# A change to a kernel

A Trainium2 kernel in Tile for eight cores. Each change is traced through the code before it is run; then its result is given, and at the end why.

## The inputs

From the reference program:

~~~python
D_MODEL = 2048
BATCH = 1
SEQ = 512
DEPTH = 1
HEAD_DIM = 128
N_HEADS = D_MODEL // HEAD_DIM
N_HEADS_A = N_HEADS // 2
N_HEADS_B = N_HEADS - N_HEADS_A
WIDTH_A = N_HEADS_A * HEAD_DIM
WIDTH_B = N_HEADS_B * HEAD_DIM
DIL_CONFIGS = ((128, 1), (512, 4), (2048, 16))
DIL_BLOCK = 128
NSA_KV_GROUPS = 2
NSA_HPG = N_HEADS_B // NSA_KV_GROUPS
KV_WIDTH_B = NSA_KV_GROUPS * HEAD_DIM
CMP_BLOCK = 32
CMP_STRIDE = 16
CMP_HIDDEN = 2 * HEAD_DIM
SEL_BLOCK = 64
SEL_TOP_N = 16
SEL_FORCED_LOCAL = 2
SEL_Q_CHUNK = 64
FORCE_BONUS = 1.0e3
WIN_SIZE = 512
WIN_BLOCK = 128
N_GATES = 3
FFN_HIDDEN = -(-(8 * D_MODEL) // (3 * 256)) * 256
RMS_EPS = 1e-6
NEG_INF = -1e30
COL_SIZES = (WIDTH_A, WIDTH_A, WIDTH_A,
             WIDTH_B,
             KV_WIDTH_B, KV_WIDTH_B,
             KV_WIDTH_B, KV_WIDTH_B,
             KV_WIDTH_B, KV_WIDTH_B,
             N_HEADS_B * N_GATES)
P_IN = sum(COL_SIZES)
kernel_name = "hybrid_dilated_nsa_swiglu_block"
def setup_float32(seed: int = 0) -> dict:
    key = jax.random.key(0)
    ks = jax.random.split(key, 20)
    f32 = jnp.float32
    nrm = lambda k, shape, fan_in: jax.random.normal(k, shape, f32) * (fan_in ** -0.5)
    gain = lambda k, shape: 1.0 + 0.02 * jax.random.normal(k, shape, f32)
    return {
        "x": jax.random.normal(ks[0], (BATCH, SEQ, D_MODEL), f32),
        "norm1_g": gain(ks[1], (DEPTH, D_MODEL)),
        "w_in": nrm(ks[2], (DEPTH, D_MODEL, P_IN), D_MODEL),
        "cmp_pe_k": 0.1 * jax.random.normal(ks[3], (DEPTH, CMP_BLOCK, HEAD_DIM), f32),
        "cmp_w1_k": nrm(ks[4], (DEPTH, CMP_BLOCK * HEAD_DIM, CMP_HIDDEN), CMP_BLOCK * HEAD_DIM),
        "cmp_w2_k": nrm(ks[5], (DEPTH, CMP_HIDDEN, HEAD_DIM), CMP_HIDDEN),
        "cmp_pe_v": 0.1 * jax.random.normal(ks[6], (DEPTH, CMP_BLOCK, HEAD_DIM), f32),
        "cmp_w1_v": nrm(ks[7], (DEPTH, CMP_BLOCK * HEAD_DIM, CMP_HIDDEN), CMP_BLOCK * HEAD_DIM),
        "cmp_w2_v": nrm(ks[8], (DEPTH, CMP_HIDDEN, HEAD_DIM), CMP_HIDDEN),
        "grp_norm_a": gain(ks[9], (DEPTH, WIDTH_A)),
        "grp_norm_b": gain(ks[10], (DEPTH, WIDTH_B)),
        "w_out": nrm(ks[11], (DEPTH, WIDTH_A + WIDTH_B, D_MODEL), WIDTH_A + WIDTH_B),
        "norm2_g": gain(ks[12], (DEPTH, D_MODEL)),
        "w_gate": nrm(ks[13], (DEPTH, D_MODEL, FFN_HIDDEN), D_MODEL),
        "w_up": nrm(ks[14], (DEPTH, D_MODEL, FFN_HIDDEN), D_MODEL),
        "w_down": nrm(ks[15], (DEPTH, FFN_HIDDEN, D_MODEL), FFN_HIDDEN),
        "final_g": gain(ks[16], (D_MODEL,)),
    }
def setup_float32(seed=0):
    import zlib
    import numpy as np
    out = dict(_drawn_inputs(seed))
    spreads = {}
    factors = {'norm1_g': 2.71,
     'cmp_pe_k': 8.0,
     'grp_norm_a': 15.389,
     'grp_norm_b': 15.802,
     'norm2_g': 5.2,
     'final_g': 8.433,
     'cmp_pe_v': 3.109}
    for name, (base, spread) in spreads.items():
        noise = np.random.default_rng([zlib.crc32(name.encode()), seed]).standard_normal(out[name].shape)
        drawn = base * np.exp(spread * noise) if base else spread * noise
        out[name] = __import__('jax').numpy.asarray(drawn.astype(out[name].dtype))
    for name, factor in factors.items():
        out[name] = (out[name] * factor).astype(out[name].dtype)
    return out
def setup_inputs():
    return {k: jnp.asarray(v).astype(jnp.bfloat16) for k, v in setup_float32(0).items()}
~~~

## The kernel

This version passes the check below.

~~~python
import numpy as np
import concourse.bass as bass
from concourse import mybir
from concourse.libnrt import (
    PhysicalAddress,
    get_dma_mask_from_physical,
    logical_to_physical_core_id,
)
BF = mybir.dt.bfloat16
F32 = mybir.dt.float32
ACTF = mybir.ActivationFunctionType
ALU = mybir.AluOpType
AX = mybir.AxisListType
S, D, HD = 512, 2048, 128
FF = 5632
FC = FF // 8
NODE = 128
NEG = -1e30
EPS = 1e-6
SCALE = 1.0 / float(np.sqrt(128.0))
C8 = ("core_a", "core_b", "hbm")
def input_shard_spec():
    return {
        "w_gate": (None, None, C8),
        "w_up": (None, None, C8),
        "w_down": (None, C8, None),
        "w_out": (None, None, C8),
        "norm2_g": (None, C8),
        "grp_norm_a": (None, C8),
        "grp_norm_b": (None, C8),
    }
def _tables():
    i = np.arange(1, 17, dtype=np.float64)
    slopes = np.exp2(-8.0 * i / 16).astype(np.float32).astype(np.float64)
    sa, sb = slopes[0::2], slopes[1::2]
    p = np.arange(128)[:, None]
    j = np.arange(512)[None, :]
    d = p + 384 - j
    mult = ((d >= 0) & (d <= 128)).astype(int) + ((d >= 0) & (d % 4 == 0)) + ((d >= 0) & (d % 16 == 0))
    lnm = np.where(mult > 0, np.log(np.maximum(mult, 1)), 0.0)
    t = np.arange(512).reshape(4, 128).T[:, :, None]
    c = np.arange(31)[None, None, :]
    rel = t - (16 * c + 31)
    out = np.zeros((8, 128, 1024 + 124), np.float32)
    for r in range(8):
        out[r, :, 0:512] = np.where(mult > 0, -sa[r] * d + lnm, NEG)
        out[r, :, 512:1024] = np.where(d >= 0, -sb[r] * d, NEG)
        out[r, :, 1024:] = np.where(rel >= 0, -sb[r] * rel, NEG).reshape(128, 124)
    return out
def _plan(node_parity, dests, count):
    phys_of = [logical_to_physical_core_id(lg, node_parity, trn_type="TRN2") for lg in range(NODE)]
    progs = {}
    for lg, ps in enumerate(phys_of):
        taken, writes = 0, []
        for rank in dests(lg % 8):
            pd = phys_of[lg - lg % 8 + rank]
            free = get_dma_mask_from_physical(ps, pd) & ~taken
            mine = [e for e in range(16) if free >> e & 1][:count]
            assert len(mine) == count
            eng = sum(1 << e for e in mine)
            taken |= eng
            writes.append((pd, eng))
        progs[ps] = (lg % 8, writes)
    return progs
def _group(rank):
    return [rank - rank % 4 + i for i in range(4)]
def _send(tc, cc, sem, dests, count, pieces_of_rank):
    plans = {}
    for arm in tc.SwitchCoreId([mybir.EngineType.Pool], n=4 * NODE):
        par = arm.node_id_4 & 1
        if par not in plans:
            plans[par] = _plan(par, dests, count)
        rank, writes = plans[par][arm.pa.phys]
        trs = []
        for pd, eng in writes:
            pa = PhysicalAddress.from_phys(pd)
            pieces = [
                ([src], [bass.Dst(dst, rid=pa.rid, pnc=pa.pnc, write_sem=sem.sem)])
                for src, dst in pieces_of_rank(rank)
            ]
            trs.append(bass.RemoteDMATransfer(dma_engine_mask=eng, pieces=pieces))
        cc.remote_dma_fused(trs)
def _group_send(tc, cc, sem, pieces_of_rank):
    _send(tc, cc, sem, _group, 4, pieces_of_rank)
def _pair_send(tc, cc, sem, flip, pieces_of_rank):
    _send(tc, cc, sem, lambda rank: [rank ^ flip], 8, pieces_of_rank)
def kernel(tc, ins, outs):
    nc = tc.nc
    out = outs[0]
    pid = nc.partition_id()
    r4 = pid % 4
    G8 = [list(range(8))]
    v, s, g, te = nc.vector, nc.scalar, nc.gpsimd, nc.tensor
    tabs_d = nc.inline_tensor(_tables(), "biastabs")
    ident_d = nc.inline_tensor(np.eye(128, dtype=np.float32), "ident32")
    bo = (np.kron(np.eye(16), np.ones((8, 8))) / D).astype(np.float32)
    sel8_d = nc.inline_tensor(np.tile(np.eye(8, dtype=np.float32), (1, 16)), "sel8")
    blk_d = nc.inline_tensor(bo, "blockones")
    with (
        tc.sbuf_pool(name="cst", bufs=1) as cst,
        tc.sbuf_pool(name="ovl", bufs=1) as ovl,
        tc.sbuf_pool(name="wk", bufs=3) as wk,
        tc.sbuf_pool(name="wp", bufs=8) as wp,
        tc.sbuf_pool(name="wn", bufs=5) as wn,
        tc.psum_pool(name="pmm", bufs=2) as pmm,
        tc.psum_pool(name="psc", bufs=2) as psc,
        tc.psum_pool(name="ptp", bufs=2) as ptp,
        tc.psum_pool(name="pac", bufs=2) as pac,
    ):
        T = lambda name, shape, dt=BF: cst.tile(shape, dt, name=name)
        O = lambda name, shape, off, dt=BF: ovl.tile(shape, dt, name=name, offset=off)
        xt = [O(f"xt{i}", [128, 1024], 40960 + 2048 * i) for i in range(4)]
        ident = T("ident", [128, 128], F32)
        identb = T("identb", [128, 128])
        ones32 = T("ones32", [128, 128], F32)
        vec1, vecs = T("vec1", [8, 128]), T("vecs", [128, 128])
        wkv, wqb, wka, wqa, wva = [O(nm, [128, 8, 256], 4096 * i) for i, nm in enumerate(("wkv", "wqb", "wka", "wqa", "wva"))]
        wvs = O("wvs", [128, 8, 134], 20480)
        tabs = T("tabs", [128, 1148], F32)
        w1k, w1v = O("w1k", [128, 8, 256], 57344), O("w1v", [128, 8, 256], 61440)
        w2k, w2v = T("w2k", [128, 2, 128]), T("w2v", [128, 2, 128])
        wo = T("wo", [128, 16, 256])
        wga = [O("wga0", [128, 4, 768], 40960)] + [T(f"wga{i}", [128, 4, 768]) for i in range(1, 4)]
        wgb = [O("wgb0", [128, 4, 640], 47104)] + [T(f"wgb{i}", [128, 4, 640]) for i in (1, 2)] + [O("wgb3", [128, 4, 640], 71680)]
        wdn = O("wdn", [128, 6, D], 0)
        xown = T("xown", [128, 4, 256])
        gf = O("gf", [128, 256], 64768)
        gf8 = O("gf8", [8, 256], 63488)
        sel8 = O("sel8", [8, 128], 64000, F32)
        sel8b = O("sel8b", [8, 128], 64512)
        blk = T("blk", [128, 128], F32)
        x2 = ins["x"][0]
        w_in = ins["w_in"][0].rearrange("(k p) c -> p k c", p=128)
        sy = nc.sync
        flow = []
        def ld(dst, src, depth=4):
            inst = sy.dma_start(out=dst, in_=src)
            if len(flow) >= depth:
                tc.add_manual_dep(
                    inst.ins,
                    flow[-depth].ins.name,
                    mybir.DependencyInfo(mybir.DependencyClass.Sync, mybir.DependencyReason.DATA),
                    reason="bounded prefetch queue",
                )
            flow.append(inst)
        hi3 = (r4 + 1) // 4
        m1, m4 = pid % 2, pid // 4
        bsel = (m1 + m4) % 2
        r2 = r4 // 2
        pr = pid // 2
        def wcol(dst, off, n, step=8):
            for k in range(0, 8, step):
                ld(dst[:, k : k + step, :], w_in[:, bass.ds(bsel * 8 + k, step), bass.ds(off, n)])
        def ldx(i):
            ld(xt[i][:], x2[128 * i : 128 * i + 128, bass.ds(bsel * 1024, 1024)])
        ldx(0)
        s.dma_start(out=ident[:], in_=ident_d[:, :])
        g.memset(vecs[:], 0.0)
        ld(vec1[:], ins["norm1_g"][0].rearrange("(k p) -> k p", p=128)[bass.ds(bsel * 8, 8), :])
        for i in range(1, 4):
            ldx(i)
        s.dma_start(out=vecs[0:2, :], in_=ins["norm2_g"][0].rearrange("(k p) -> k p", p=128))
        s.dma_start(out=vecs[2:3, :], in_=ins["grp_norm_a"][0:1, :])
        s.dma_start(out=vecs[3:4, :], in_=ins["grp_norm_b"][0:1, :])
        s.dma_start(out=vecs[32:64, :], in_=ins["cmp_pe_k"][0])
        s.dma_start(out=vecs[64:96, :], in_=ins["cmp_pe_v"][0])
        wcol(wkv, r4 * 256 + hi3 * 256 + 4096, 256, 4)
        wcol(wqb, pr * 256 + 3072, 256, 4)
        wcol(wvs[:, :, 0:128], r2 * 512 + m4 * 128 + 4864, 128)
        wcol(wvs[:, :, 128:134], pr * 6 + 5632, 6)
        wcol(wka, pr * 256 + 1024, 256, 4)
        ld(tabs[:, 512:1148], tabs_d[bass.ds(pid, 1), :, 512:1148].squeeze(0))
        wcol(wqa, pr * 256, 256, 4)
        wcol(wva, pr * 256 + 2048, 256, 4)
        for w1, nm in ((w1k, "cmp_w1_k"), (w1v, "cmp_w1_v")):
            w1d = ins[nm][0].rearrange("(l p) c -> p l c", p=128)
            for l in (0, 4):
                ld(w1[:, l : l + 4, :], w1d[:, bass.ds(r4 * 8 + l, 4), :], 3)
        ld(tabs[:, 0:512], tabs_d[bass.ds(pid, 1), :, 0:512].squeeze(0), 3)
        for w2, nm in ((w2k, "cmp_w2_k"), (w2v, "cmp_w2_v")):
            ld(w2[:], ins[nm][0].rearrange("(j p) c -> p j c", p=128), 3)
        wov = ins["w_out"][0].rearrange("(k p) c -> p k c", p=128)
        for k in (8, 12, 0, 4):
            ld(wo[:, k : k + 4, :], wov[:, k : k + 4, :], 3)
        ld(xown[:], x2.rearrange("(i p) c -> p i c", p=128)[:, :, bass.ds(pid * 256, 256)], 3)
        ld(blk[:], blk_d[:, :])
        gfv = ins["final_g"].rearrange("(f n) -> f n", f=8)
        ld(gf8[:], gfv)
        ld(sel8[:], sel8_d[:, :])
        def late_loads():
            wgv = ins["w_gate"][0].rearrange("(k p) c -> p k c", p=128)
            wuv = ins["w_up"][0].rearrange("(k p) c -> p k c", p=128)
            for k in range(0, 16, 2):
                w, m = wga[k // 4], k % 4
                ld(w[:, m : m + 2, 0:384], wgv[:, k : k + 2, 0:384], 3)
                ld(w[:, m : m + 2, 384:768], wuv[:, k : k + 2, 0:384], 3)
            for q in range(4):
                ks = slice(4 * q, 4 * q + 4)
                ld(wgb[q][:, :, 0:320], wgv[:, ks, 384:704], 2)
                ld(wgb[q][:, :, 320:384], wuv[:, ks, 640:704], 2)
                ld(wgb[q][:, :, 384:640], wuv[:, ks, 384:640], 2)
            wdv = ins["w_down"][0]
            for j in range(5):
                for c in range(0, D, 1024):
                    ld(wdn[:, j, c : c + 1024], wdv[128 * j : 128 * j + 128, c : c + 1024], 2)
            ld(wdn[0:64, 5, :], wdv[640:704, :], 2)
        v.tensor_copy(identb[:], ident[:])
        v.memset(ones32[:], 1.0)
        mhalf = T("mhalf", [128, 8], F32)
        v.memset(mhalf[:], -0.5)
        onesb = T("onesb", [128, 4])
        v.memset(onesb[:], 0.0)
        v.memset(onesb[:, 0:1], 1.0)
        v.memset(onesb[:, 3:4], 1.0)
        sel16 = T("sel16", [16, 2])
        v.tensor_copy(sel16[:, :], ident[0:16, 0:16].rearrange("p (r a) -> p a r", a=2)[:, :, 0])
        for r in range(1, 8):
            v.tensor_tensor(sel16[:], sel16[:], ident[0:16, 2 * r : 2 * r + 2], op=ALU.add)
        vps = ptp.tile([128, 1024], BF, tag="tp")
        te.transpose(vps[:, 0:8], vec1[:], identb[0:8, 0:8])
        g1c = T("g1c", [128, 8], F32)
        v.tensor_copy(g1c[:], vps[:, 0:8])
        vc = T("vc", [128, 128], F32)
        kT = [T(f"kT{t}", [128, 528]) for t in range(4)]
        vS, vW = T("vS", [128, 4, 128]), T("vW", [128, 4, 128])
        hpr = T("hpr", [128, 4, 124], F32)
        oall = [[T(f"oall{h}{a}", [128, 8, 256]) for a in range(2)] for h in range(2)]
        ssall = [T(f"ssall{h}", [16, 256]) for h in range(2)]
        hall = [T(f"hall{h}", [128, 16, 256]) for h in range(2)]
        s2all = [T(f"s2all{h}", [128, 8, 2], F32) for h in range(2)]
        hxr = [T(f"hxr{h}", [128, 2, 256]) for h in range(2)]
        prec = [oall[h][a] for h in range(2) for a in range(2)]
        fall = [hall[i // 2][:, 8 * (i % 2) : 8 * (i % 2) + 8, :] for i in range(4)]
        R = lambda name, shape, off, dt=BF: O(name, shape, 32768 + off, dt)
        rkv, rqb, rka, rqa = [R(nm, [128, 512], o) for nm, o in (("rkv", 0), ("rqb", 1024), ("rka", 3072), ("rqa", 4096))]
        rvs, rva = R("rvs", [128, 268], 2048), R("rva", [128, 4, 128], 5120)
        rssq = R("rssq", [128, 4], 2688, F32)
        pkv, pqb = O("pkv", [128, 2, 512], 49152), O("pqb", [128, 2, 512], 53760)
        pka, pqa = O("pka", [128, 2, 512], 71680), O("pqa", [128, 2, 512], 73728)
        pva = R("pva", [128, 2, 4, 128], 6144)
        pvs = O("pvs", [128, 2, 4, 67], 55808)
        pairs = [rkv, rqb, rka, rqa, rvs, rva, rssq]
        shared = pairs + kT + [vS, vW, hpr] + oall[0] + oall[1] + ssall + hall + s2all + hxr
        with tc.collective(replica_groups=G8, shared_outs=[b[:] for b in shared], sems=32) as cc:
            sems = list(cc.sems)
            def take():
                return sems.pop(0)
            def bcast(dst, src, **kw):
                sem = take()
                n = cc.remote_dma_broadcast_einops(dst, src, remote_sem=sem, **kw)
                cc.wait_inc(sem, n, acquire=[dst])
            def rsqrt_cols(dst, src, mul, n):
                tmp = wk.tile([128, 8], F32, tag="rsq")
                if mul is None:
                    v.tensor_scalar(tmp[:, 0:n], src, EPS, None, op0=ALU.add)
                else:
                    v.tensor_scalar(tmp[:, 0:n], src, mul, EPS, op0=ALU.mult, op1=ALU.add)
                g.tensor_tensor(dst, tmp[:, 0:n], mhalf[:, 0:n], op=ALU.pow)
            def bcast_cols(dst, cols, n):
                ps = ptp.tile([128, 512], F32, tag="tp")
                for i in range(n):
                    dg = wk.tile([128, 128], F32, tag="dg32")
                    v.tensor_scalar(dg[:], ident[:], cols[:, i : i + 1], None, op0=ALU.mult)
                    te.matmul(ps[:, 128 * i : 128 * i + 128], ones32[:], dg[:], start=True, stop=True)
                v.tensor_copy(dst, ps[:, 0 : 128 * n])
            xT = O("xT", [128, 8, S], 24576)
            ssq = T("ssq", [128, 4], F32)
            rstd = T("rstd", [128, 4], F32)
            rbc = T("rbc", [128, S], F32)
            junk = O("junk", [128, 1024], 65536)
            junk2 = T("junk2", [128, 256])
            kvT = O("kvT", [128, S], 52224)
            kaT, qaT, qbT = T("kaT", [128, S]), T("qaT", [128, S]), T("qbT", [128, S])
            vA = T("vA", [128, 4, 128])
            vsw = O("vsw", [128, 4, 64], 53248)
            gates = T("gates", [128, 4, 3], F32)
            def in_norm(h):
                for i in (2 * h, 2 * h + 1):
                    s.activation(junk[:], xt[i][:], ACTF.Square, accum_out=ssq[:, i : i + 1])
                    ps = ptp.tile([128, 8, 128], BF, tag="tp")
                    for k in range(8):
                        te.transpose(ps[:, k, :], xt[i][:, 128 * k : 128 * k + 128], identb[:])
                    v.tensor_tensor(
                        xT[:, :, 128 * i : 128 * i + 128], ps[:], g1c[:].unsqueeze(2).to_broadcast([128, 8, 128]), op=ALU.mult
                    )
            def pair(flip, pieces, acq):
                sem = take()
                _pair_send(tc, cc, sem, flip, pieces)
                cc.wait_inc(sem, 8, acquire=acq, expected_ns=2500)
            def send_ssq():
                pair(1, lambda rank: [(ssq[:], rssq[:])], [rssq[:]])
            def in_rsq():
                st = wk.tile([128, 4], F32, tag="ro")
                v.tensor_tensor(st[:], ssq[:], rssq[:], op=ALU.add)
                rsqrt_cols(rstd[:], st[:], 1.0 / D, 4)
            def in_bc():
                bcast_cols(rbc[:], rstd[:], 4)
            def part_mm(w, h):
                ps = pmm.tile([128, 512], F32, tag="mm")
                for m in range(2):
                    for k in range(8):
                        te.matmul(
                            ps[:, 256 * m : 256 * m + 256], w[:, k, 128 * m : 128 * m + 128], xT[:, k, 256 * h : 256 * h + 256],
                            start=k == 0, stop=k == 7,
                        )
                return ps[:].rearrange("p (m t) -> p m t", m=2)
            def part_copy(ps, part, h):
                s.copy(part[:, :, 256 * h : 256 * h + 256], ps)
            def part_scale(ps, part, h, scl=1.0):
                hs = slice(256 * h, 256 * h + 256)
                v.scalar_tensor_tensor(
                    part[:, :, hs], ps, scl, rbc[:, hs].unsqueeze(1).to_broadcast([128, 2, 256]), op0=ALU.mult, op1=ALU.mult
                )
            def own(part, m, lo, n):
                return part[:].rearrange("p m t -> p (m t)")[:, bass.ds(m * 512 + lo, n)]
            def send_kvp():
                pair(4, lambda rank: [(pkv[:, 1 - rank // 4, :], rkv[:])], [rkv[:]])
            def kv_sum():
                v.tensor_tensor(kvT[:], own(pkv, m4, 0, 512), rkv[:], op=ALU.add)
                v.tensor_tensor(kvT[:], kvT[:], rbc[:], op=ALU.mult)
            def send_qb():
                pair(1, lambda rank: [(pqb[:, 1 - rank % 2, :], rqb[:])], [rqb[:]])
            def qb_sum():
                v.tensor_tensor(qbT[:], own(pqb, m1, 0, 512), rqb[:], op=ALU.add)
            def send_a(h):
                hs, hi = slice(256 * h, 256 * h + 256), slice(2 * h, 2 * h + 2)
                def pieces(rank):
                    m = 1 - rank % 2
                    return [
                        (pka[:, m, hs], rka[:, hs]),
                        (pqa[:, m, hs], rqa[:, hs]),
                        (pva[:, m, hi, :].rearrange("p i d -> p (i d)"), rva[:, hi, :].rearrange("p i d -> p (i d)")),
                    ]
                pair(1, pieces, [rka[:, hs], rqa[:, hs], rva[:, hi, :]])
            def a_sum(h):
                hs, hi = slice(256 * h, 256 * h + 256), slice(2 * h, 2 * h + 2)
                v.tensor_tensor(kaT[:, hs], own(pka, m1, 256 * h, 256), rka[:, hs], op=ALU.add)
                v.tensor_tensor(qaT[:, hs], own(pqa, m1, 256 * h, 256), rqa[:, hs], op=ALU.add)
            def va_sum(h):
                hi = slice(2 * h, 2 * h + 2)
                pv = pva[:].rearrange("p m i d -> p (m i d)")[:, bass.ds(m1 * 512 + 256 * h, 256)]
                v.tensor_tensor(
                    vA[:, hi, :].rearrange("p i d -> p (i d)"), pv, rva[:, hi, :].rearrange("p i d -> p (i d)"), op=ALU.add
                )
            def tok(h):
                ps = pmm.tile([128, 512], F32, tag="mm")
                for ii in range(2):
                    i = 2 * h + ii
                    for k in range(8):
                        te.matmul(ps[:, 134 * ii : 134 * ii + 134], xT[:, k, 128 * i : 128 * i + 128], wvs[:, k, :], start=k == 0, stop=k == 7)
                for ii in range(2):
                    i = 2 * h + ii
                    o = 134 * ii
                    s.copy(pvs[:, :, i, 0:64], ps[:, o : o + 128].rearrange("p (m c) -> p m c", m=2))
                    s.copy(pvs[:, :, i, 64:67], ps[:, o + 128 : o + 134].rearrange("p (m c) -> p m c", m=2))
            def send_vsp():
                pair(1, lambda rank: [(pvs[:, 1 - rank % 2, :, :].rearrange("p i c -> p (i c)"), rvs[:])], [rvs[:]])
            def vs_sum():
                st = wk.tile([128, 4, 67], F32, tag="vst")
                flat = st[:].rearrange("p i c -> p (i c)")
                v.tensor_tensor(flat, pvs[:].rearrange("p m i c -> p (m i c)")[:, bass.ds(m1 * 268, 268)], rvs[:], op=ALU.add)
                v.tensor_tensor(st[:], st[:], rstd[:].unsqueeze(2).to_broadcast([128, 4, 67]), op=ALU.mult)
                v.tensor_copy(vsw[:], st[:, :, 0:64])
                gt = wk.tile([128, 4, 3], F32, tag="gt")
                s.activation(gt[:], st[:, :, 64:67], ACTF.Tanh, scale=0.5)
                v.tensor_scalar(gates[:], gt[:], 0.5, 0.5, op0=ALU.mult, op1=ALU.add)
            def va(h):
                ps = pmm.tile([128, 512], F32, tag="mm")
                for ii in range(2):
                    i = 2 * h + ii
                    for k in range(8):
                        te.matmul(
                            ps[:, 256 * ii : 256 * ii + 256], xT[:, k, 128 * i : 128 * i + 128], wva[:, k, :], start=k == 0, stop=k == 7
                        )
                for ii in range(2):
                    i = 2 * h + ii
                    s.activation(
                        pva[:, :, i, :], ps[:, 256 * ii : 256 * ii + 256].rearrange("p (m d) -> p m d", m=2),
                        ACTF.Copy, scale=rstd[:, i : i + 1],
                    )
            def vec_cols():
                vps2 = ptp.tile([128, 1024], BF, tag="tp")
                te.transpose(vps2[:, 0:128], vecs[:], identb[:])
                v.tensor_copy(vc[:], vps2[:, 0:128])
            def send_kv():
                sem = take()
                _group_send(tc, cc, sem, lambda rank: [(kvT[:], kT[rank % 4][:, 0:S])])
                cc.wait_inc(sem, 16, acquire=[t[:, 0:S] for t in kT], expected_ns=2500)
            def send_vs():
                sem = take()
                def pieces(rank):
                    r = rank % 4
                    dst, c = (vS, vW)[r // 2], 64 * (r % 2)
                    return [(vsw[:, i, :], dst[:, i, c : c + 64]) for i in range(4)]
                _group_send(tc, cc, sem, pieces)
                cc.wait_inc(sem, 16, acquire=[vS[:], vW[:]], expected_ns=2500)
            kcmp = T("kcmp", [128, 31])
            vcmp = T("vcmp", [31, 128])
            hh = T("hh", [128, 2, 2, 31])
            kp = T("kp", [128, 2, 8, 31])
            def compress_pe():
                for t in range(2):
                    src = kT[t][:, bass.ds(r4 * 8, 496)].rearrange("p (c l) -> p l c", l=16)[:, 0:8, :]
                    pe = vc[:, bass.ds(r4 * 8 + 32 + 32 * t, 8)].unsqueeze(2).to_broadcast([128, 8, 31])
                    v.tensor_tensor(kp[:, t, :, :], src, pe, op=ALU.add)
            def compress1():
                ps = pac.tile([128, 512], F32, tag="acc")
                for t, w1 in enumerate((w1k, w1v)):
                    for j in range(2):
                        o = (2 * t + j) * 31
                        for l in range(8):
                            te.matmul(ps[:, o : o + 31], w1[:, l, 128 * j : 128 * j + 128], kp[:, t, l, :], start=l == 0, stop=l == 7)
                return ps
            def compress_send(ps):
                hs = O("hs", [128, 124], 70656, F32)
                v.tensor_copy(hs[:], ps[:, 0:124])
                sem = take()
                _group_send(tc, cc, sem, lambda rank: [(hs[:], hpr[:, rank % 4, :])])
                cc.wait_inc(sem, 16, acquire=[hpr[:]], expected_ns=2500)
            def compress2():
                hx = O("hx", [128, 124], 70144, F32)
                v.tensor_reduce(hx[:], hpr[:].rearrange("p r f -> p f r"), axis=AX.X, op=ALU.add)
                th = O("th", [128, 124], 71168, F32)
                s.activation(th[:], hx[:], ACTF.Tanh, scale=0.5)
                return hx, th
            def compress3(hx, th):
                v.tensor_scalar(th[:], th[:], 0.5, 0.5, op0=ALU.mult, op1=ALU.add)
                v.tensor_tensor(hh[:].rearrange("p t j c -> p (t j c)"), hx[:], th[:], op=ALU.mult)
                ps = pac.tile([128, 512], F32, tag="acc")
                for j in range(2):
                    te.matmul(ps[:, 0:31], w2k[:, j, :], hh[:, 0, j, :], start=j == 0, stop=j == 1)
                for j in range(2):
                    te.matmul(ps[0:31, 128:256], hh[:, 1, j, :], w2v[:, j, :], start=j == 0, stop=j == 1)
                s.copy(kcmp[:], ps[:, 0:31])
                s.copy(vcmp[:], ps[0:31, 128:256])
            def score_of(kind, i):
                qs = slice(128 * i, 128 * i + 128)
                if kind == "C":
                    return 31, qbT[:, qs], kcmp[:], tabs[:, 1024 + 31 * i : 1055 + 31 * i], gates[:, i, 0:1]
                n = 128 * (i + 1)
                qT, kk, t0, gate = {
                    "A": (qaT, kaT, 0, None),
                    "S": (qbT, kT[2], 512, gates[:, i, 1:2]),
                    "W": (qbT, kT[3], 512, gates[:, i, 2:3]),
                }[kind]
                t0 += 384 - 128 * i
                return n, qT[:, qs], kk[:, 0:n], tabs[:, t0 : t0 + n], gate
            def Sc(items):
                sps = psc.tile([128, 512], F32, tag="sc")
                rs = wk.tile([128, 4], F32, tag="rs")
                o, todo, sts = 0, [], []
                for kind, i in items:
                    n, q, k, tab, gate = score_of(kind, i)
                    te.matmul(sps[:, o : o + n], q, k, start=True, stop=True)
                    todo.append((kind, i, n, sps[:, o : o + n], tab, gate))
                    o += n
                for x, (kind, i, n, sp, tab, gate) in enumerate(todo):
                    sb = wk.tile([128, n], F32, tag="sb", name="sb") if n > 31 else wn.tile([128, n], F32, tag="sbs", name="sbs")
                    nm = wn.tile([128, 1], F32, tag="nm")
                    v.tensor_tensor_reduce(sb[:], sp, tab, -1.0, 1e20 if kind == "C" else 3e38, ALU.add, ALU.min, nm[:])
                    pb = wn.tile([128, n], BF, tag="pb" if n > 31 else "pbs")
                    s.activation(pb[:], sb[:], ACTF.Exp, bias=nm[:], scale=-1.0, accum_out=rs[:, x : x + 1])
                    sts.append([kind, i, n, pb, gate])
                return [rs, sts]
            def Dg(grp):
                rs, sts = grp
                m = len(sts)
                if sts[0][0] == "C":
                    v.tensor_scalar(rs[:, 0:m], rs[:, 0:m], 1e-30, None, op0=ALU.max)
                ri = wk.tile([128, 4], F32, tag="ri")
                v.reciprocal(ri[:, 0:m], rs[:, 0:m])
                for x, st in enumerate(sts):
                    dg = wp.tile([128, 128], BF, tag="dgb")
                    if st[4] is None:
                        v.tensor_scalar(dg[:], identb[:], ri[:, x : x + 1], None, op0=ALU.mult)
                    else:
                        v.tensor_scalar(dg[:], identb[:], ri[:, x : x + 1], st[4], op0=ALU.mult, op1=ALU.mult)
                    st.append(dg)
            def P(grp):
                pt = ptp.tile([128, 512], F32, tag="tp")
                ptb = wp.tile([128, 512], BF, tag="ptb")
                o = 0
                rows = 128
                for st in grp[1]:
                    kind, i, n, pb, gate, dg = st
                    if kind == "C":
                        rows, n = 31, 128
                        te.matmul(pt[0:31, o : o + 128], pb[:], dg[:], start=True, stop=True)
                    else:
                        for kb in range(i + 1):
                            te.matmul(
                                pt[:, o + 128 * kb : o + 128 * kb + 128], pb[:, 128 * kb : 128 * kb + 128], dg[:], start=True, stop=True
                            )
                    st.append(ptb[0:rows, o : o + n])
                    o += n
                return ptb[0:rows, 0:o], pt[0:rows, 0:o]
            def Pa(grp):
                d, x = P(grp)
                s.copy(d, x)
            def Pv(grp):
                d, x = P(grp)
                v.tensor_copy(d, x)
            def V(sts, defer=False):
                ops = pac.tile([128, 512], F32, tag="acc")
                o = ops[:, 0:128]
                mm = []
                for kind, i, n, pb, gate, dg, ptb in sts:
                    if kind == "C":
                        mm.append((vcmp[:], ptb))
                    else:
                        vt = {"A": vA, "S": vS, "W": vW}[kind]
                        for kb in range(i + 1):
                            mm.append((vt[:, kb, :], ptb[:, 128 * kb : 128 * kb + 128]))
                for j, (l, r) in enumerate(mm):
                    te.matmul(o, l, r, start=j == 0, stop=j == len(mm) - 1)
                kind, i = sts[0][0:2]
                h, a = i // 2, 0 if kind == "A" else 1
                cs = slice(128 * (i % 2), 128 * (i % 2) + 128)
                def evac():
                    s.activation(osq[h][a][:, cs], o, ACTF.Square)
                    v.tensor_scalar(osend[h][a][:, cs], o, vc[:, 2 + a : 3 + a], None, op0=ALU.mult)
                if defer:
                    return evac
                evac()
            hres = [O(f"hres{h}", [128, 2, 256], 65536, F32) for h in range(2)]
            osend = [[O(f"osend{h}{a}", [128, 256], 52224 + 1024 * h + 512 * a) for a in range(2)] for h in range(2)]
            sssend = [T(f"sssend{h}", [2, 256]) for h in range(2)]
            hsend = [O(f"hsend{h}", [128, 2, 256], 54272 + 1024 * h) for h in range(2)]
            s2send = [T(f"s2send{h}", [128, 2], F32) for h in range(2)]
            osq = [[O(f"osq{h}{a}", [128, 256], 56320 + 512 * a) for a in range(2)] for h in range(2)]
            def send_o(h, a):
                bcast(oall[h][a][:], osend[h][a][:], repeat="R p f -> S p R f")
            def send_ss(h):
                ps = pac.tile([128, 512], F32, tag="acc")
                for a in range(2):
                    te.matmul(ps[0:2, 0:256], onesb[:, 2 * a : 2 * a + 2], osq[h][a][:], start=a == 0, stop=a == 1)
                s.copy(sssend[h][:], ps[0:2, 0:256])
                bcast(ssall[h][:], sssend[h][:], repeat="R a f -> S (R a) f")
            def out_rsq(h):
                pss = psc.tile([128, 512], F32, tag="sc")
                for ii in range(2):
                    cs = slice(128 * ii, 128 * ii + 128)
                    te.matmul(pss[:, 2 * ii : 2 * ii + 2], ssall[h][:, cs], sel16[:], start=True, stop=True)
                ro = wk.tile([128, 4], F32, tag="ro")
                rsqrt_cols(ro[:], pss[:, 0:4], 1.0 / 1024, 4)
                return ro
            def out_mm(h, a):
                ps = pmm.tile([128, 512], F32, tag="mm")
                for ii in range(2):
                    cs = slice(128 * ii, 128 * ii + 128)
                    po = ps[:, 256 * ii : 256 * ii + 256]
                    for r in range(8):
                        te.matmul(po, oall[h][a][:, r, cs], wo[:, 8 * a + r, :], start=r == 0, stop=r == 7)
                return ps
            def out_b(h, a, ps, ro):
                for ii in range(2):
                    i = 2 * h + ii
                    v.scalar_tensor_tensor(
                        hres[h][:, ii, :], ps[:, 256 * ii : 256 * ii + 256], ro[:, 2 * ii + a : 2 * ii + a + 1], xown[:, i, :],
                        op0=ALU.mult, op1=ALU.add,
                    )
            def out_a(h, a, ps, ro):
                hb = O(f"hb{h}", [128, 2, 256], 67584 + 1024 * h)
                for ii in range(2):
                    v.scalar_tensor_tensor(
                        hb[:, ii, :], ps[:, 256 * ii : 256 * ii + 256], ro[:, 2 * ii + a : 2 * ii + a + 1], hres[h][:, ii, :],
                        op0=ALU.mult, op1=ALU.add,
                    )
                return hb
            def out_send(h, hb):
                pt = ptp.tile([128, 2, 2, 128], BF, tag="tp")
                for ii in range(2):
                    for j in range(2):
                        te.transpose(pt[:, j, ii, :], hb[:, ii, 128 * j : 128 * j + 128], identb[:])
                for j in range(2):
                    v.tensor_scalar(hsend[h][:, j, :], pt[:, j, :, :].rearrange("p a b -> p (a b)"), vc[:, j : j + 1], None, op0=ALU.mult)
                bcast(hall[h][:].rearrange("p (r a) f -> p r a f", a=2), hsend[h][:], repeat="R p a f -> S p R a f")
                for ii in range(2):
                    s.activation(junk2[:], hb[:, ii, :], ACTF.Square, accum_out=s2send[h][:, ii : ii + 1])
                bcast(s2all[h][:], s2send[h][:], repeat="R p a -> S p R a")
                bcast(hxr[h][:], hb[:], rearrange="R (S p) i n -> S (p R) i n", sizes={"S": 8, "p": 16})
            actT = O("actT", [128, 6, S], 57344)
            rbt = [None, None]
            def ffn_norm(h):
                s2 = wk.tile([128, 2], F32, tag="s2")
                v.tensor_reduce(s2[:], s2all[h][:].rearrange("p r a -> p a r"), axis=AX.X, op=ALU.add)
                r2 = wk.tile([128, 2], F32, tag="r2")
                rsqrt_cols(r2[:], s2[:], 1.0 / D, 2)
                return r2
            def ffn_bc(h, r2):
                rbt[h] = O(f"rb{h}", [128, 256], 69632 + 1024 * h, F32)
                bcast_cols(rbt[h][:], r2, 2)
            def ffn_half(h):
                hs = slice(256 * h, 256 * h + 256)
                def proj(w4, c0):
                    ps = pmm.tile([128, 512], F32, tag="mm")
                    for k in range(16):
                        te.matmul(ps[:, 0:256], w4[k // 4][:, k % 4, c0 : c0 + 128], hall[h][:, k, :], start=k == 0, stop=k == 15)
                    return ps
                def gate_of(pg, n):
                    gg = wk.tile([128, 256], F32, tag="sb", name="gg")
                    v.tensor_tensor(gg[0:n, :], pg[0:n, 0:256], rbt[h][0:n, :], op=ALU.mult)
                    sg = wk.tile([128, 256], F32, tag="pb", name="sg")
                    s.activation(sg[0:n, :], gg[0:n, :], ACTF.Tanh, scale=0.5)
                    v.scalar_tensor_tensor(gg[0:n, :], sg[0:n, :], 1.0, gg[0:n, :], op0=ALU.add, op1=ALU.mult)
                    return gg
                def act_of(gg, pu, j, n):
                    uu = wp.tile([128, 256], F32, tag="ptb", name="uu")
                    v.scalar_tensor_tensor(uu[0:n, :], pu, 0.5, rbt[h][0:n, :], op0=ALU.mult, op1=ALU.mult)
                    v.tensor_tensor(actT[0:n, j, hs], gg[0:n, :], uu[0:n, :], op=ALU.mult)
                def tile_j(j, r2=None):
                    if j == 5:
                        pg = proj(wgb, 256)
                        gg = gate_of(pg, 64)
                        act_of(gg, pg[64:128, 0:256], 5, 64)
                        return
                    w4, g0, u0 = (wga, 128 * j, 384 + 128 * j) if j < 3 else (wgb, 128 * j - 384, 128 * j)
                    pg = proj(w4, g0)
                    if r2 is not None:
                        ffn_bc(h, r2)
                    gg = gate_of(pg, 128)
                    pu = proj(w4, u0)
                    act_of(gg, pu[:, 0:256], j, 128)
                return tile_j
            def down_cols(i, cs):
                if 0 in cs:
                    pbs[i] = O(f"pbuf{i}", [128, D], 24576 + 4096 * i)
                pb = pbs[i]
                for c in cs:
                    ps = pmm.tile([128, 512], F32, tag="mm")
                    for k in range(6):
                        kk = 128 if k < 5 else 64
                        te.matmul(
                            ps[:], actT[0:kk, k, 128 * i : 128 * i + 128], wdn[0:kk, k, 512 * c : 512 * c + 512],
                            start=k == 0, stop=k == 5,
                        )
                    if c % 2:
                        s.copy(pb[:, 512 * c : 512 * c + 512], ps[:])
                    else:
                        v.tensor_copy(pb[:, 512 * c : 512 * c + 512], ps[:])
            def down_send(i):
                pb = pbs[i]
                bcast(prec[i][:], pb[:], rearrange="R (S p) (f n) -> S (p f) R n", sizes={"S": 8, "p": 16, "f": 8})
            def fin_sum(i):
                ps = psc.tile([128, 512], F32, tag="sc")
                te.matmul(ps[:, 0:256], identb[:], hxr[i // 2][:, i % 2, :], start=True, stop=False)
                for r in range(8):
                    te.matmul(ps[:, 0:256], identb[:], prec[i][:, r, :], start=False, stop=r == 7)
                sq = wk.tile([128, 1], F32, tag="sq")
                s.activation(junk2[:], ps[:, 0:256], ACTF.Square, accum_out=sq[:])
                return ps, sq
            def fin_rms(ps, sq):
                p1 = pac.tile([128, 512], F32, tag="acc")
                te.matmul(p1[:, 0:1], blk[:], sq[:], start=True, stop=True)
                rf = wk.tile([128, 1], F32, tag="rf")
                rsqrt_cols(rf[:], p1[:, 0:1], None, 1)
                return ps, rf
            def fin_out(i, ps, rf):
                fs = O(f"fs{i}", [128, 256], 52224 + 512 * i)
                v.scalar_tensor_tensor(fs[:], ps[:, 0:256], rf[:], gf[:], op0=ALU.mult, op1=ALU.mult)
                bcast(fall[i], fs[:], repeat="R p n -> S p R n")
                ov = out[0, 128 * i : 128 * i + 128, :].rearrange("(r t) (f n) -> t f r n", t=16, f=8)
                sy.dma_start(out=ov, in_=fall[i])
            pbs = {}
            def final_gain():
                gps = ptp.tile([128, 512], F32, tag="tp")
                te.matmul(gps[:, 0:256], sel8b[:], gf8[:], start=True, stop=True)
                v.tensor_copy(gf[:], gps[:, 0:256])
            ET = mybir.EngineType
            with tc.manual_schedule(engines={ET.PE, ET.DVE, ET.Activation, ET.Pool}):
                in_norm(0)
                in_norm(1)
                send_ssq()
                kv0 = part_mm(wkv, 0)
                part_copy(kv0, pkv, 0)
                kv1 = part_mm(wkv, 1)
                part_copy(kv1, pkv, 1)
                in_rsq()
                send_kvp()
                qb0 = part_mm(wqb, 0)
                in_bc()
                part_scale(qb0, pqb, 0, SCALE)
                qb1 = part_mm(wqb, 1)
                part_scale(qb1, pqb, 1, SCALE)
                send_qb()
                kv_sum()
                send_kv()
                tok(0)
                tok(1)
                send_vsp()
                vec_cols()
                ka0 = part_mm(wka, 0)
                part_scale(ka0, pka, 0)
                qb_sum()
                qa0 = part_mm(wqa, 0)
                part_scale(qa0, pqa, 0, SCALE)
                va(0)
                send_a(0)
                b0 = Sc([("S", 0), ("W", 0)])
                b1 = Sc([("S", 1), ("W", 1)])
                compress_pe()
                cps = compress1()
                compress_send(cps)
                vs_sum()
                send_vs()
                Dg(b0)
                Dg(b1)
                ka1 = part_mm(wka, 1)
                part_scale(ka1, pka, 1)
                Pa(b0)
                Pa(b1)
                s2 = Sc([("S", 2)])
                w2_ = Sc([("W", 2)])
                a_sum(0)
                qa1 = part_mm(wqa, 1)
                part_scale(qa1, pqa, 1, SCALE)
                a01 = Sc([("A", 0), ("A", 1)])
                va_sum(0)
                hx, th = compress2()
                va(1)
                send_a(1)
                Dg(a01)
                compress3(hx, th)
                cc_ = Sc([("C", i) for i in range(4)])
                Pv(a01)
                a0, a1 = [[x] for x in a01[1]]
                V(a0)
                V(a1)
                send_o(0, 0)
                Dg(cc_)
                Dg(s2)
                Dg(w2_)
                Pa(cc_)
                cm = cc_[1]
                V(b0[1] + [cm[0]])
                V(b1[1] + [cm[1]])
                send_o(0, 1)
                send_ss(0)
                Pa(s2)
                Pv(w2_)
                a_sum(1)
                va_sum(1)
                late_loads()
                s3 = Sc([("S", 3)])
                w3 = Sc([("W", 3)])
                Dg(s3)
                Dg(w3)
                psa = out_mm(0, 0)
                Pa(s3)
                Pa(w3)
                ro = out_rsq(0)
                psb = out_mm(0, 1)
                out_b(0, 0, psa, ro)
                hb = out_a(0, 1, psb, ro)
                v2 = V(s2[1] + w2_[1] + [cm[2]], True)
                v3 = V(s3[1] + w3[1] + [cm[3]], True)
                out_send(0, hb)
                v2()
                v3()
                send_o(1, 1)
                a2 = Sc([("A", 2)])
                a3 = Sc([("A", 3)])
                Dg(a2)
                Dg(a3)
                Pa(a2)
                Pv(a3)
                V(a2[1])
                V(a3[1])
                send_o(1, 0)
                send_ss(1)
                v.tensor_copy(sel8b[:], sel8[:])
                final_gain()
                r2a = ffn_norm(0)
                gu = ffn_half(0)
                gu(0, r2a)
                gu(1)
                ro = out_rsq(1)
                psb = out_mm(1, 1)
                psa = out_mm(1, 0)
                out_b(1, 1, psb, ro)
                hb = out_a(1, 0, psa, ro)
                gu(2)
                out_send(1, hb)
                gu(3)
                gu(4)
                r2b = ffn_norm(1)
                gu(5)
                gu = ffn_half(1)
                gu(0, r2b)
                for j in range(1, 6):
                    gu(j)
                down_cols(0, (0, 1, 2, 3))
                down_send(0)
                st = None
                for i in range(1, 4):
                    down_cols(i, (0,))
                    if st:
                        fin_out(i - 2, *st)
                    down_cols(i, (1, 2))
                    st = fin_sum(i - 1)
                    down_cols(i, (3,))
                    down_send(i)
                    st = fin_rms(*st)
                fin_out(2, *st)
                fin_out(3, *fin_rms(*fin_sum(3)))
~~~

## The check

Each version is built for the chip and then run in the instruction-level simulator with its race detector on. The run must end, and the outputs must be finite and agree with the reference within bounds. A version can fail by a data race, a semaphore race, a deadlock, NaN or inf, wrong values, a read of memory that it has not written, or a refusal by the build. The simulator fills memory that was never written with NaN and refuses most reads of bytes that still belong to an earlier tile. Tile gives a tile its slot at its first write; tiles of one tag take their slots in the order in which the code first writes them, while other ready work may be reordered; a deadlock over slots is found when the kernel is built. The race detector takes semaphore waits and drains, with what follows from them, as order. Queue order serves between TensorE's matmuls and transposes, except in the row-tile case below; on another engine it does not order a compute instruction's write after an earlier compute instruction's read, whatever the distance. It also counts as data races, when nothing orders them, two engines on one PSUM bank and 32-partition quadrant, reads included; two matmuls from different row tiles of one tiling mode into one bank and quadrant; and two Pool instructions in which different Q7 cores both read or both write the same 16 partitions, the cores being counted from each operand's start partition. A wait on an engine's compute instruction covers its earlier compute instructions. Most reads of SBUF or PSUM bytes last written under another tensor's name are refused, padding included.

## Change 1, to the kernel above

~~~diff
--- before.py
+++ after.py
@@ -259,7 +259,7 @@
             def bcast_cols(dst, cols, n):
                 ps = ptp.tile([128, 512], F32, tag="tp")
                 for i in range(n):
-                    dg = wk.tile([128, 128], F32, tag="dg32")
+                    dg = wn.tile([128, 128], F32, tag="dg32")
                     v.tensor_scalar(dg[:], ident[:], cols[:, i : i + 1], None, op0=ALU.mult)
                     te.matmul(ps[:, 128 * i : 128 * i + 128], ones32[:], dg[:], start=True, stop=True)
                 v.tensor_copy(dst, ps[:, 0 : 128 * n])
@@ -316,8 +316,9 @@
             def send_kvp():
                 pair(4, lambda rank: [(pkv[:, 1 - rank // 4, :], rkv[:])], [rkv[:]])
             def kv_sum():
-                v.tensor_tensor(kvT[:], own(pkv, m4, 0, 512), rkv[:], op=ALU.add)
-                v.tensor_tensor(kvT[:], kvT[:], rbc[:], op=ALU.mult)
+                ps = psc.tile([128, 512], F32, tag="sc")
+                v.tensor_tensor(ps[:], own(pkv, m4, 0, 512), rkv[:], op=ALU.add)
+                v.tensor_tensor(kvT[:], ps[:], rbc[:], op=ALU.mult)
             def send_qb():
                 pair(1, lambda rank: [(pqb[:, 1 - rank % 2, :], rqb[:])], [rqb[:]])
             def qb_sum():
@@ -458,7 +459,7 @@
                     sb = wk.tile([128, n], F32, tag="sb", name="sb") if n > 31 else wn.tile([128, n], F32, tag="sbs", name="sbs")
                     nm = wn.tile([128, 1], F32, tag="nm")
                     v.tensor_tensor_reduce(sb[:], sp, tab, -1.0, 1e20 if kind == "C" else 3e38, ALU.add, ALU.min, nm[:])
-                    pb = wn.tile([128, n], BF, tag="pb" if n > 31 else "pbs")
+                    pb = wn.tile([128, n], BF, tag="pb", name="pb", bufs=7) if n > 31 else wn.tile([128, n], BF, tag="pbs", name="pbs")
                     s.activation(pb[:], sb[:], ACTF.Exp, bias=nm[:], scale=-1.0, accum_out=rs[:, x : x + 1])
                     sts.append([kind, i, n, pb, gate])
                 return [rs, sts]
@@ -668,6 +669,8 @@
                 v.tensor_copy(gf[:], gps[:, 0:256])
             ET = mybir.EngineType
             with tc.manual_schedule(engines={ET.PE, ET.DVE, ET.Activation, ET.Pool}):
+                warm = wk.tile([128, 4], F32, tag="ro")
+                s.activation(warm[:], mhalf[:, 0:4], ACTF.Square)
                 in_norm(0)
                 in_norm(1)
                 send_ssq()
@@ -677,69 +680,69 @@
                 part_copy(kv1, pkv, 1)
                 in_rsq()
                 send_kvp()
+                in_bc()
                 qb0 = part_mm(wqb, 0)
-                in_bc()
                 part_scale(qb0, pqb, 0, SCALE)
+                kv_sum()
                 qb1 = part_mm(wqb, 1)
                 part_scale(qb1, pqb, 1, SCALE)
+                send_kv()
                 send_qb()
-                kv_sum()
-                send_kv()
+                vec_cols()
+                ka0 = part_mm(wka, 0)
+                part_scale(ka0, pka, 0)
+                qa0 = part_mm(wqa, 0)
+                part_scale(qa0, pqa, 0, SCALE)
+                qb_sum()
+                compress_pe()
+                b0 = Sc([("S", 0), ("W", 0)])
+                b1 = Sc([("S", 1), ("W", 1)])
+                cps = compress1()
+                compress_send(cps)
+                va(0)
+                send_a(0)
                 tok(0)
                 tok(1)
                 send_vsp()
-                vec_cols()
-                ka0 = part_mm(wka, 0)
-                part_scale(ka0, pka, 0)
-                qb_sum()
-                qa0 = part_mm(wqa, 0)
-                part_scale(qa0, pqa, 0, SCALE)
-                va(0)
-                send_a(0)
-                b0 = Sc([("S", 0), ("W", 0)])
-                b1 = Sc([("S", 1), ("W", 1)])
-                compress_pe()
-                cps = compress1()
-                compress_send(cps)
+                ka1 = part_mm(wka, 1)
+                part_scale(ka1, pka, 1)
+                hx, th = compress2()
+                a_sum(0)
+                va_sum(0)
+                a01 = Sc([("A", 0), ("A", 1)])
+                compress3(hx, th)
+                cc_ = Sc([("C", i) for i in range(4)])
+                Dg(a01)
+                qa1 = part_mm(wqa, 1)
+                part_scale(qa1, pqa, 1, SCALE)
+                Pv(a01)
+                a0, a1 = [[x] for x in a01[1]]
                 vs_sum()
                 send_vs()
-                Dg(b0)
-                Dg(b1)
-                ka1 = part_mm(wka, 1)
-                part_scale(ka1, pka, 1)
-                Pa(b0)
-                Pa(b1)
-                s2 = Sc([("S", 2)])
-                w2_ = Sc([("W", 2)])
-                a_sum(0)
-                qa1 = part_mm(wqa, 1)
-                part_scale(qa1, pqa, 1, SCALE)
-                a01 = Sc([("A", 0), ("A", 1)])
-                va_sum(0)
-                hx, th = compress2()
-                va(1)
-                send_a(1)
-                Dg(a01)
-                compress3(hx, th)
-                cc_ = Sc([("C", i) for i in range(4)])
-                Pv(a01)
-                a0, a1 = [[x] for x in a01[1]]
                 V(a0)
                 V(a1)
                 send_o(0, 0)
+                Dg(b0)
+                Dg(b1)
                 Dg(cc_)
-                Dg(s2)
-                Dg(w2_)
+                va(1)
+                send_a(1)
+                Pa(b0)
+                Pv(b1)
                 Pa(cc_)
+                s2 = Sc([("S", 2)])
+                w2_ = Sc([("W", 2)])
                 cm = cc_[1]
                 V(b0[1] + [cm[0]])
                 V(b1[1] + [cm[1]])
                 send_o(0, 1)
                 send_ss(0)
+                Dg(s2)
+                Dg(w2_)
+                a_sum(1)
+                va_sum(1)
                 Pa(s2)
                 Pv(w2_)
-                a_sum(1)
-                va_sum(1)
                 late_loads()
                 s3 = Sc([("S", 3)])
                 w3 = Sc([("W", 3)])
~~~

### Trace

1. Hunks in order.
- `bcast_cols`: `dg32` moves from `wk` (3 slots) to `wn` (5), 512 B each.
- `kv_sum`: the sum goes to a `psc` tile, tag `sc` (2 banks), then `kvT` is written from it.
- `Sc`: `pb` in `wn` goes from 5 to 7 slots; `pbs` stays at 5.
- A `warm` tile (tag `ro`, `wk`) is written by ACT from `mhalf`.
- The schedule from `in_bc()` to `late_loads()` is reordered: `send_kv` before `send_qb`, compress and A scores earlier, `Dg(b0)`/`Dg(b1)` much later.

2. Space grows, so the sum in bytes per partition, each tile rounded up to 32.
- `ovl` ends at `wgb3`: 71680 + 5120 = 76800.
- `cst` up to `blk`: 1792 (ident, identb, ones32, vec1, vecs) + 4608 tabs + 1024 w2 + 8192 wo + 18432 wga + 10240 wgb + 2048 xown + 512 = 46848.
- mhalf through hxr: 128 + 512 + 4224 + 2048 + 1984 + 16384 + 1024 + 16384 + 128 + 2048 = 44864.
- ssq through gates 6784; kcmp, vcmp, hh, kp 1568; sssend, s2send 1088. `cst` = 101152.
- `wk` without dg32: 4480 × 3 = 13440.
- `wp`: (256 + 1024) × 8 = 10240.
- `wn`: (128 + 32 + 64 + 512) × 5 + 1024 × 7 = 10848.
- Total 212480. The Trainium skill's SBUF page gives 224 − 16 ≈ 208 KiB, which is 212992. It fits with a few hundred bytes spare. Tight, but inside.

3. `kv_sum` operands. `v.tensor_tensor(ps[:], own(pkv, m4, 0, 512), rkv[:], op=ALU.add)` has two SBUF inputs and a 2 KiB fp32 output in PSUM. The Trainium skill's PSUM page requires 4-byte writes there, and this is fp32. The second instruction has one PSUM input, `ps`, and SBUF `rbc`, within the one-PSUM-input limit. Both are DVE, and Tile adds the wait between them. `rbc` is written by `in_bc()`, now called before `kv_sum()`; `rkv` is acquired in `send_kvp`. The next `sc` tile is b0's, whose matmul has `start=True` and takes the tag's other bank. Closed.

4. `warm`: `s.activation(warm[:], mhalf[:, 0:4], ACTF.Square)`. `v.memset(mhalf[:], -0.5)` writes all 8 columns earlier. `warm` is never read; its `ro` slot is free after its writer. Closed.

5. `pb` slots. First writes: b0 takes 1, 2; b1 takes 3, 4; a01 takes 5, 6. None is freed until `Pv(a01)`. C uses `pbs`, four of five. s2 and w2 come after `Pv(a01)`, `Pa(b0)` and `Pv(b1)` on PE. At most six are held before them, so seven suffice.

6. `rs` has three slots in `wk`. Writers: b0, b1, a01 hold all three, since `Dg(b0)` and `Dg(b1)` now come late. `cc_ = Sc(...)` needs a fourth, and `Dg(a01)` is written after it. Does this lock?
- The fourth first write is ACT's Exp with `accum_out=rs[:, x : x + 1]`.
- A slot comes back when DVE runs `v.reciprocal(ri[:, 0:m], rs[:, 0:m])` of a01.
- DVE ahead of that: compress3's two ops (need `th`, an ACT Tanh earlier than the cc Exp), then four `tensor_tensor_reduce`. These need the C matmuls, which need `s.copy(kcmp[:], ...)`, also earlier on ACT.
- The reduces write `sbs` (four of five) and `nm` (five slots; a01's two are read by Exps already ahead on ACT). None waits on a cc Exp.
- So DVE reaches `Dg(a01)`, whose inputs are a01's Exps only; the slot is freed and ACT continues.
The cycle exists only if b0's slot had to be reused: `Dg(b0)` stands behind `vs_sum`, which waits for ACT's gate Tanh behind the cc Exps. But slots come from a free pool, so a01's serves. Not a cycle, though the ACT Exp waits for work written later in the code on another engine.

7. After that: s2's `rs` follows `Dg(b0)`, `Dg(b1)`, `Dg(cc_)` on DVE, all free of ACT work behind s2. `dgb`: a01's 2 are released by `P(a01)` on PE; b0 2 + b1 2 + cc 4 = 8 of 8. s2 and w2 take two after `Pa(b0)`. `ptb` peaks well below 8. `ri` is consumed inside each `Dg`.

8. PSUM tags. `acc`: compress1's tile is emptied by the `hs` copy, compress3's by two ACT copies ahead of the cc Exps; V(a0) and V(a1) take the two banks. `tp`: a01's tile is evacuated by DVE. `mm`: ka0 and qa0 by DVE, va and tok by ACT in PE order. No holder waits for a later one.

9. Overlay bytes. osq00 (56320–56832) overlies `pvs` (55808–56880). Its first write is V(a0)'s evacuation, after `vs_sum()` and `send_vsp()` have read `pvs`. osend00 (52224–52736) overlies `kvT`, last read in `send_kv` and long before. `hx` 70144–70640, `hs` 70656–71152, `th` 71168–71664 are disjoint. wgb3 over pka/pqa is loaded in `late_loads()`, after `a_sum(1)`. Closed.

10. Sources before use. `vec_cols()` precedes `compress_pe()`; `send_kv` precedes both it and the S and W scores; `qb_sum()` precedes b0. `a_sum(0)` follows `send_a(0)` and precedes a01; `va_sum(0)` precedes V(a0). `gates` is read in `Dg(b0)` and `Dg(cc_)`, after `vs_sum()`. vS and vW are read in `V(b0[1] + ...)`, after `send_vs()`. `pva` half 1 is written by `va(1)` while `send_a(0)` sends half 0: disjoint.

11. Cores. Each send takes its own semaphore, in the same order on every core, and the count is unchanged. Could one core's wait need a later send? Pool runs ssq, kvp, kv, qb, compress, a(0), vsp, vs, o(0,0), a(1). Each source depends only on receipts to its left: `hs` on `kT`, `pqb` on `rbc`, `pva` on `rstd`, `vsw` on `rvs`. Even a Pool queue that blocked on every wait would advance. Closed.

12. `dg32` with five slots: four tiles in `in_bc`, each freed by its matmul. The move changes no order of data.

13. Weighing. No race, unwritten read or wrong value appears. The riskiest access is the fourth `rs` tile in `Sc` of C, closed by a01's `v.reciprocal` being reachable on DVE without ACT. Next is the SBUF total, only a few hundred bytes below the limit of about 208 KiB. The forecast is a pass, with a slot deadlock or lack of space as the remaining risks.

Verdict before the run: it passes the check (chance of passing: 72 in 100).

### Result

The version passed the check.

## Why change 1 passed

A near version deadlocked:

~~~text
concourse.bass_interp.DeadlockException: Deadlock detected!
Tile pb_4238 (needed by I-4239, InstActivation from kernel.py::463) is waiting for a slot of tag 'pb' (without tag= or offset=, a tile's tag is its name) of pool 'wn' (bufs=5); all of that tag's slots are held by pb_2542, pb_2547, pb_2556, pb_2561, pb_4233.
Tile wgb3_156 (needed by I-5498, InstDMACopy from kernel.py::137) is waiting for a slot of tag 'offset=71680 bytes=5120 bufs=1 align_bytes=32' of pool 'ovl' (bufs=1); live tiles on the bytes of that tag's free slots: pka_254, pqa_255.
If the tiles on a line above must be live at the same time, raise bufs= for their tag or give some of them another tag.
[cut]
~~~

From that version to this one:

~~~diff
--- before.py
+++ after.py
@@ -460,5 +460,5 @@
                     nm = wn.tile([128, 1], F32, tag="nm")
                     v.tensor_tensor_reduce(sb[:], sp, tab, -1.0, 1e20 if kind == "C" else 3e38, ALU.add, ALU.min, nm[:])
-                    pb = wn.tile([128, n], BF, tag="pb" if n > 31 else "pbs")
+                    pb = wn.tile([128, n], BF, tag="pb", name="pb", bufs=7) if n > 31 else wn.tile([128, n], BF, tag="pbs", name="pbs")
                     s.activation(pb[:], sb[:], ACTF.Exp, bias=nm[:], scale=-1.0, accum_out=rs[:, x : x + 1])
                     sts.append([kind, i, n, pb, gate])
~~~

The weakest place is the `pb` tag in pool `wn`. The reordered schedule writes `b0`, `b1` and `a01`, two `pb` tiles each, before any of them is consumed: `Dg(b0)`, `Dg(b1)`, `Pa(b0)` and `Pv(b1)` now stand after `Pv(a01)`. Six tiles are live at once, and `bufs=7` in `Sc` holds them.

The near version lacks only that line and keeps five slots. Its message shows `pb_4238` waiting with `bufs=5`. The holders `pb_2542`, `pb_2547`, `pb_2556`, `pb_2561` and `pb_4233` are, by count and order, likely the four tiles of `b0` and `b1` plus the first of `a01`. The second Exp of `a01` cannot start, so `Dg(a01)` and `Pv(a01)` cannot finish. The matmuls that would free the slots of `b0` stand behind them on PE in the manual schedule. The `wgb3` line is likely a consequence, since `a_sum(1)`, which frees `pka` and `pqa`, is never reached.

In the kernel before the change, `Pa(b0)` and `Pa(b1)` precede `s2`, `w2_` and `a01`, so at most four are live.

The deciding rule, that a tile needs a free slot of its tag at its first write, comes from the check's text and the message.

On a chip. No chip run of this version is shown, and a pass in the simulator leaves that open.

The trace in hindsight. The forecast was right. Step 5 decided it: six `pb` tiles are held before `Pv(a01)`, and the near version's five holders plus one waiter recount to that six. The one false wording is step 13's "without ACT": by step 6, DVE still waits there for ACT's Tanh, its `kcmp` copy and a01's Exps, though not for a cc Exp. Step 2's total recounts to 212480 B, a few hundred bytes under the limit of about 212,800, and the build accepted the space. The result also settles step 6's doubt: the fourth `rs` tile does not lock, because `Dg(a01)` frees a slot without needing a cc Exp. Step 5 did not spell out that five slots would lock. No step rested on left-out lines.

To carry over. When a reordering in a manual schedule moves consumers of a pooled tile behind later producers of the same tag, count the tiles live before the first release and compare that with the tag's slots.
